# A change to a kernel

A Trainium2 kernel in raw Bass. Each change is traced through the code before it is run; then its result is given, and at the end why.

## The inputs

From the reference program:

~~~python
D_MODEL = 1024
BATCH = 1
SEQ = 512
DEPTH = 2
DEC_BATCH = 8
DEC_SEQ = 1
PAST_LEN = 4096
PAGE_SIZE = 128
D_MIX = D_MODEL
POOL_WIDTH = D_MIX // 4
POOL_WINDOWS = (2, 4, 8, 16)
POOL_GROUPS = len(POOL_WINDOWS)
POOL_GROUP_DIM = POOL_WIDTH // POOL_GROUPS
POOL_STATE = max(POOL_WINDOWS) - 1
MLSTM_WIDTH = D_MIX // 2
MLSTM_HEADS = 4
MLSTM_HEAD_DIM = MLSTM_WIDTH // MLSTM_HEADS
MLSTM_CHUNK = 128
GMLP_WIDTH = D_MIX // 4
GMLP_GROUPS = 4
GMLP_GROUP_DIM = GMLP_WIDTH // GMLP_GROUPS
GMLP_CHUNK = 128
D_IN = POOL_WIDTH + 4 * MLSTM_WIDTH + 2 * MLSTM_HEADS + 2 * GMLP_WIDTH
D_FF = 2816
N_EXPERTS = 8
TOP_K = 2
D_FF_EXPERT = 1408
PLE_DIM = 256
N_DENSE = (DEPTH + 1) // 2
N_MOE = DEPTH // 2
RMS_EPS = 1e-6
kernel_name = "hybrid_pool_mlstm_gmlp_decoder_step"
~~~

The reference program's inputs, by name, type and shape:

~~~text
x_prompt: float32 [1, 512, 1024]
x_sample: float32 [8, 1, 1024]
state_pool: float32 [2, 8, 15, 256]
state_mlstm_C: float32 [2, 8, 4, 128, 128]
state_mlstm_n: float32 [2, 8, 4, 128]
state_mlstm_m: float32 [2, 8, 4]
p_prompt: float32 [2, 1, 512, 256]
p_sample: float32 [2, 8, 1, 256]
norm_mix_pre: float32 [2, 1024]
norm_mix_post: float32 [2, 1024]
norm_ffn_pre: float32 [2, 1024]
norm_ffn_post: float32 [2, 1024]
norm_ple: float32 [2, 1024]
w_in: float32 [2, 1024, 2824]
pool_w: float32 [2, 4, 64, 64]
pool_scale: float32 [2, 256]
mlstm_b_i: float32 [2, 4]
mlstm_b_f: float32 [2, 4]
mlstm_norm_w: float32 [2, 512]
gmlp_norm_w: float32 [2, 256]
gmlp_ws: float32 [2, 4, 128, 128]
gmlp_bs: float32 [2, 4, 128]
w_out: float32 [2, 1024, 1024]
ffn_w_gate: float32 [1, 1024, 2816]
ffn_w_up: float32 [1, 1024, 2816]
ffn_w_down: float32 [1, 2816, 1024]
moe_router_w: float32 [1, 1024, 8]
moe_router_b: float32 [1, 8]
moe_w_gate: float32 [1, 8, 1024, 1408]
moe_w_up: float32 [1, 8, 1024, 1408]
moe_w_down: float32 [1, 8, 1408, 1024]
ple_w_gate: float32 [2, 1024, 1024]
ple_w_proj: float32 [2, 256, 1024]
~~~

## The kernel

This version passes the check below. Parts that the changes do not touch are left out, as marked.

~~~python
import concourse.bass as bass
from concourse import mybir
from contextlib import ExitStack
f32 = mybir.dt.float32
f32r = mybir.dt.float32r
u32 = mybir.dt.uint32
ACT = mybir.ActivationFunctionType
ALU = mybir.AluOpType
AXX = mybir.AxisListType.X
P = 128
DEPTH, DM, SEQ, NB = 2, 1024, 512, 8
TOK = SEQ + NB
HALF = TOK // 2
DC = DM // P
TT = SEQ // P
# ... lines 16 to 69 left out
def build(nc, A, O):
    ctx = ExitStack()
    with ctx:
        def sb(name, shape, dt=f32):
            return ctx.enter_context(nc.sbuf_tensor(name, shape, dt))
        def sem(name):
            return ctx.enter_context(nc.semaphore(name))
        x = sb("x", [P, DC, TOK])
        with nc.sbuf_tensor("hx_lo_b", [P, 2, DM], f32r) as hx_lo_b, nc.sbuf_tensor("in0r", [P, 5 * CAP + HALF - CAP], f32r) as in0r:
            pass
        with nc.sbuf_tensor("under_xg", [P, DC, TOK], f32), nc.sbuf_tensor("xg_hi", [P, DC, P], f32r) as xg_hi, \
                nc.sbuf_tensor("xg_lo", [P, DC, P], f32r) as xg_lo:
            pass
        with nc.sbuf_tensor("under_put7", [P, 17, TOK], f32), nc.sbuf_tensor("put7", [P, TOK], f32r) as put7, \
                nc.sbuf_tensor("put7x", [P, TOK], f32r) as put7x:
# ... lines 85 to 110 left out
        with nc.sbuf_tensor("h_hi", [P, DC, TOK], f32r) as h_hi, \
                nc.sbuf_tensor("h_lo", [P, DC, TOK], f32r) as h_lo:
            pass
        with nc.sbuf_tensor("y_hi", [P, DC, TOK], f32r) as y_hi, \
                nc.sbuf_tensor("y_lo", [P, DC, TOK], f32r) as y_lo:
            pass
        with nc.sbuf_tensor("htok", [P, 5, DM], f32) as htok:
            pass
        with nc.sbuf_tensor("rows_raw", [P, 5, DM], f32), nc.sbuf_tensor("hx_lo_a", [P, 3, DM], f32r) as hx_lo_a:
            pass
        ra = sb("region_a", [P, 2 * DC * TOK])
        with nc.sbuf_tensor("gu", [P, FCH, TOK], f32) as gu:
            pass
        with nc.sbuf_tensor("dw", [P, 6, DM], f32r) as dw, nc.sbuf_tensor("ring_more", [P, RING - 8, DM], f32) as ring_more:
            pass
        with nc.sbuf_tensor("rows", [H, 6, TOK], f32) as rows:
            pass
        with nc.sbuf_tensor("gu_hi", [P, FCH, TOK], f32r) as gu_hi, \
                nc.sbuf_tensor("gu_lo", [P, FCH, TOK], f32r) as gu_lo:
            pass
        with nc.sbuf_tensor("hx_hi", [P, 5, DM], f32r) as hx_hi:
# ... lines 132 to 135 left out
        with nc.sbuf_tensor("p_hi", [P, 2, TOK], f32r) as p_hi, \
                nc.sbuf_tensor("p_lo", [P, 2, TOK], f32r) as p_lo:
            pass
        rc = sb("region_c", [P, 2, 2, EXT])
        with nc.sbuf_tensor("wlo", [P, 4, KMAX * P], f32r) as wlo, nc.sbuf_tensor("whi", [P, 4, KMAX * P], f32r) as whi:
# ... lines 141 to 146 left out
        with nc.sbuf_tensor("ys1", [P, DM], f32) as ys1:
            pass
        with nc.sbuf_tensor("yhl", [P, 2, 2, P], f32r) as yhl, nc.sbuf_tensor("yxhl", [P, 2, 2, P], f32r) as yxhl:
# ... lines 150 to 176 left out
        rt_col = sb("rt_col", [P, 5])
# ... lines 178 to 275 left out
        def hx_lo(t):
            return hx_lo_a[:, t] if t < 3 else hx_lo_b[:, t - 3]
        def first_at(k):
            return (lin if k < 4 else aux)[:, k % 4, 0:CAP]
        def first_wide(k):
            return (lin if k < 4 else aux)[:, k % 4, 0:HALF]
        def xg_at(k):
            return aux[:, 2 if k >= 6 else 3, k % 3 * CAP:(k % 3 + 1) * CAP]
        def main_bank(b, r):
            return lin[:, 2 * (b % 2) + r]
# ... lines 286 to 310 left out
        lin = ctx.enter_context(nc.psum_tensor("lin", [P, 4, 512], f32))
        aux = ctx.enter_context(nc.psum_tensor("aux", [P, 4, 512], f32))
# ... lines 313 to 332 left out
            sem(s) for s in ("g_sq", "g_mean", "g_r", "g_ms_then_vn", "g_t", "g_ev", "g_mix", "g_y"))
        acol_t, acol_ok = sem("acol_t"), sem("acol_ok")
        st_k, st_den, st_d, st_num, st_mean, st_in, st_r, st_y = (
            sem(s) for s in ("st_k", "st_den", "st_d", "st_num", "st_mean", "st_in", "st_r", "st_y"))
        C_in = [sem("C_in0"), sem("C_in1")]
        C_st = sem("C_st")
        kq_ev, kq_st, k_in, q_in, cn_ready, cq_done = (
            sem(s) for s in ("kq_ev", "kq_st", "k_in", "q_in", "cn_ready", "cq_done"))
        kv_t, kv_ev, g_st, g_in, e_ready, e_mask, s_ready = (
            sem(s) for s in ("kv_t", "kv_ev", "g_st", "g_in", "e_ready", "e_mask", "s_ready"))
        nd_ready, nd_den, sq_then_rms, ms_ok, h_row, kw_ready, c_ready, c_ev, c_out = (
            sem(s) for s in ("nd_ready", "nd_den", "sq_then_rms", "ms_ok", "h_row", "kw_ready", "c_ready", "c_ev", "c_out"))
        hm, hr, hy2 = (sem(s) for s in ("hm", "hr", "hy2"))
# ... lines 346 to 353 stand in the diff
        xg_act, xg_dve, ys_act, ys_dve = sem("xg_act"), sem("xg_dve"), sem("ys_act"), sem("ys_dve")
        all_free, all_silu, all_gu = [sem("all_free0"), sem("all_free1")], sem("all_silu"), sem("all_gu")
        yx_t, y_stored, cb_b, cb_t, cb_acc = (
            sem(s) for s in ("yx_t", "y_stored", "cb_b", "cb_t", "cb_acc"))
        y_back = [sem(f"y_back{n}") for n in range(4)]
        moe_mm = sem("moe_mm")
        put_t, put_ok, oh_t, oh_acc = (sem(s) for s in ("put_t", "put_ok", "oh_t", "oh_acc"))
        rt_lg, rt_e, rt_gate, gb_mm, gb_ok, dw_hi, dw_lo = (
            sem(s) for s in ("rt_lg", "rt_e", "rt_gate", "gb_mm", "gb_ok", "dw_hi", "dw_lo"))
        out_st, y_st = sem("out_st"), sem("y_st")
        pp_mm, pp_ev = sem("pp_mm"), sem("pp_ev")
        ctx.enter_context(nc.allow_non_contiguous_dma(reason="per-head rows and state columns are a few words each"))
        block = ctx.enter_context(nc.Block())
# ... lines 367 to 471 left out
        def _(pool):
# ... lines 473 to 494 left out
            pool.memset(rt_col[:, :], 0.0)
# ... lines 496 to 499 left out
            for L in range(DEPTH):
# ... lines 501 to 533 left out
                def window(g):
# ... lines 535 to 551 left out
                    pool.tensor_tensor(gsq[lo:lo + 64, j, 0:SEQ], gsq[lo:lo + 64, j, 0:SEQ], zz, ALU.subtract).then_inc(pool_win, 1)
# ... lines 553 to 600 left out
                if L == 0:
# ... lines 602 to 605 left out
                    for n in range(NSLOT // P):
                        pool.dma_start(xflat[:, n].rearrange("p (a c) -> p a c", c=P), zeros).then_inc(x_zero, 16)
# ... lines 608 to 613 left out
                if L:
                    pool.wait_ge(rt_idx, 2)
                    pool.wait_ge(x_zero, 16 * (NSLOT // P))
                    for t in range(5):
                        n = P if t < TT else NB
                        pool.wait_ge(htok_ok, 5 + t + 1)
                        for k in range(2):
                            pool.indirect_dma_start(out=xslot[:, :], out_offset=bass.IndirectOffsetOnAxis(ap=idxu[0:n, t, k:k + 1], axis=0),
                                                    in_=htok[0:n, t, :], in_offset=None, bounds_check=NSLOT - 1,
                                                    oob_is_err=False).then_inc(xs_scat, 16)
                    pool.wait_ge(xs_scat, 16 * 10)
                    def load_slots(at):
                        pool.dma_start(xs[:, 0, :], xslot[at:at + P, :]).then_inc(xs_in, 16)
                        pool.dma_start(xs[0:CAP2, 1, :], xslot[at + P:at + CAP, :]).then_inc(xs_in, 16)
                    for e in range(NE):
                        pool.wait_ge(xg_t, e * DC + DC)
# ... lines 630 to 639 left out
                    pool.wait_ge(rt_idx, 3)
# ... lines 641 to 655 left out
        def _(pe):
            def mm(out, lhsT, rhs, start=True, stop=True):
                return nc.tensor.matmul(out, lhsT, rhs, start=start, stop=stop)
# ... lines 659 to 677 left out
            def spread(N):
# ... lines 679 to 682 left out
                last.then_inc(rn_t, 1)
# ... lines 684 to 719 left out
            def slab(q, par, s, kc, rhs_hi, rhs_lo, order=None, ready=None, out=None, frees=False):
# ... lines 721 to 723 left out
                if out is None:
                    out = lin[:, 2 * s:2 * s + 2]
# ... lines 726 to 741 left out
            def both(N, q, means):
# ... lines 743 to 745 left out
                for k in range(DC):
                    for s in range(2):
                        by_hi(N, q, s, k, lin[:, 2 * s:2 * s + 2])
                    if k:
                        for s in range(2):
                            by_lo(N, q, s, k - 1, lin[:, 2 * s:2 * s + 2])
                    two_means(means, k)
                for s in range(2):
                    by_lo(N, q, s, DC - 1, lin[:, 2 * s:2 * s + 2])
# ... lines 755 to 776 left out
            def project_p(L, n):
                q, s, b = ple_base(L), n // 4, n % 2
                w = 2 * (q % 2) + s
                if n % 4 == 0:
                    pe.wait_ge(lo_done, q * 2 + s + 1)
                if n < 2:
                    pe.wait_ge(pair_free[b], q)
                    pe.wait_ge(p_ok, 2 * L + 3)
                else:
                    pe.wait_ge(pp_ev, 6 * L + n - 1)
                for k in range(2):
                    at = slice((2 * (n % 4) + k) * P, (2 * (n % 4) + k + 1) * P)
                    for a in range(2):
                        o = lin[:, 2 * b + a, 0:HALF]
                        mm(o, whi[:, w, at], two(p_hi[:, k])[:, a], k == 0, False)
                        mm(o, whi[:, w, at], two(p_lo[:, k])[:, a], False, False)
# ... lines 793 to 798 stand in the diff
                    for i in range(TT):
                        nc.tensor.transpose(aux[:, 2, i * H:(i + 1) * H], rows[:, R_A, i * P:(i + 1) * P], ident[0:H, 0:H])
                    for i in range(TT):
                        nc.tensor.transpose(aux[:, 2, (TT + i) * H:(TT + i + 1) * H], rows[:, R_EM, i * P:(i + 1) * P], ident[0:H, 0:H])
                    mm(aux[:, 2, 2 * TT * H:2 * TT * H + 3 * H * NB], const[0:H, C_ONE:C_ONE + 1].to_broadcast([H, P]),
                       rows[:, R_F, 0:3 * H * NB]).then_inc(acol_t, 1)
                h = head_of(n, 8)
                if h is not None:
                    hn = H * L + h
                    pe.wait_ge(c_ev, hn + 1)
                    pe.wait_ge(h_row, hn + 1)
                    for t in range(TT):
                        last = nc.tensor.transpose(aux[:, 0, t * P:(t + 1) * P], z[:, Z_K + 3 * h, t * P:(t + 1) * P], ident)
                    last.then_inc(hm, 1)
# ... lines 813 to 889 left out
            for L in range(DEPTH):
# ... lines 891 to 897 left out
                def first_two(q):
# ... lines 899 to 905 left out
                    for s, k in steps:
# ... lines 907 to 918 left out
                        chunk_of_slab(q, s, k, lin[:, 2 * s:2 * s + 2])
                if L == 0:
                    pe.wait_ge(p_ok, 1)
                    for n in range(WARM):
                        mm(aux[:, 2 + n % 2, 0:HALF], p_hi[:, 0, 0:P], p_hi[:, 0, 0:HALF])
                for n in range(2 * WIN_P):
                    q = win_base(L) + n // 2
                    if n == 0:
                        first_two(q)
                    if n >= 2:
                        slab(q, q % 2, n % 2, DC, h_hi, h_lo, frees=n == 2 * WIN_P - 1)
                    mixers(L, n)
                stream(wout_base(L), WOUT_P, kcs("wout"), (yy, yy), order=Y_ORDER,
                       ready=lambda k: pe.wait_ge(y_ok, Y_PARTS * L + Y_ORDER.index(k) + 1))
                mean_of_sum(5 * L + 1)
# ... lines 934 to 939 stand in the diff
                        if c:
                            mean_by_tiles(5 * L + 2, c - 1)
                        if c >= 4:
                            pe.wait_ge(hx_ok, c - 3)
                        for t in range(TT):
                            last = nc.tensor.transpose(lin[:, c % 4, t * P:(t + 1) * P], x[:, c, t * P:(t + 1) * P], ident)
                        last.then_inc(hx_t, 1)
                    mean_by_tiles(5 * L + 2, DC - 1)
                    pe.wait_ge(rt_oh, 1)
                    for bank, src in ((0, glog), (1, rn_by_tile)):
                        nc.tensor.transpose(aux[:, bank, 0:P], src[:, 0:P], ident)
                        nc.tensor.transpose(aux[0:NB, bank, P:P + 32], src[0:32, P:P + NB], ident[0:32, 0:32]).then_inc(rt_lg, 1)
                    for c in range(DC):
                        if c % 4 == 0:
# ... lines 954 to 959 stand in the diff
                    for u in range(1, 6):
# ... lines 961 to 966 stand in the diff
                                if part == 0 and k == DC - 1:
                                    pe.wait_ge(in0_ok, 2)
                                for t in range(5):
                                    n = P
                                    if k == 0 and part == 0:
                                        pe.wait_ge(htok_ok, t + 1)
                                    if k == 0 and part == 1:
                                        pe.wait_ge(in0_ok, t + 2)
                                    rows = hx_lo(t) if part else hx_hi[:, t]
                                    last = mm(first_wide(k), rows[0:n, k * P:(k + 1) * P], in0r[0:n, t * CAP:t * CAP + HALF], part == 0 and t == 0, part == 1 and t == 4)
                                if part:
                                    last.then_inc(xg_t, 1)
                            if part == 0:
                                last.then_inc(hx_t, 1)
                    def slots_in(e, ks):
                        for k in ks:
                            nc.tensor.transpose(xg_at(k)[:, 0:P], xs[:, 0, k * P:(k + 1) * P], ident)
                        for k in ks:
                            last = nc.tensor.transpose(xg_at(k)[:, P:CAP], xs[0:CAP2, 1, k * P:(k + 1) * P], ident[0:CAP2, 0:CAP2])
                        last.then_inc(xg_t, len(ks))
# ... lines 987 to 994 left out
                    def places():
                        pe.wait_ge(in0_ok, 7)
# ... lines 997 to 1080 left out
                    def down(e):
                        for ks in ((0, 1, 2, 3), (4, 5, 6, 7), (8, 9, 10)):
# ... lines 1083 to 1104 left out
                            if ks[0] == 0:
                                act_turned(e, 2)
                                pe.wait_ge(xs_in, (e + 1) * 32)
# ... lines 1108 to 1114 left out
                    def down_last(d, ks):
# ... lines 1116 to 1120 left out
                        for k in ks:
                            if k % 4 == 0:
                                pe.wait_ge(gu_ok, GU0 + 3 * (NE - 1) + k // 4 + 1)
                            last = mm(lin[:, (d + 2) % 4, 0:CAP], ring(n)[:, k * P:(k + 1) * P], gs[:, k], k == 0, k == FCH - 1)
# ... lines 1125 to 1160 left out
                    def experts_by_all():
# ... lines 1162 to 1172 left out
                        def gate_and_up(e):
# ... lines 1174 to 1177 left out
                            for b, wide in enumerate(BLOCKS):
# ... lines 1179 to 1181 left out
                                for c in range(wide):
                                    for r in range(2):
                                        pe.wait_ge(all_free[r], e * (FCH + DC // 2) + (4 * b + c + 1))
                                        for k in range(DC):
                                            w = ring(b * DC + k)[:, (r * wide + c) * P:(r * wide + c + 1) * P]
                                            for a in range(2):
                                                last = mm(lin[:, 2 * r + a, 0:HALF], w, two(hn(k))[:, a], k == 0, k == DC - 1)
# ... lines 1189 to 1200 left out
                        with pe.Fori(0, NE - 1) as e:
# ... lines 1202 to 1204 left out
                            for d in range(DC):
                                pe.wait_ge(all_free[d % 2], e * (FCH + DC // 2) + (FCH + d // 2 + 1))
                                for k in range(FCH):
                                    for a in range(2):
                                        last = mm(lin[:, 2 * (d % 2) + a, 0:HALF], down_slab(k, d),
# ... lines 1210 to 1214 left out
                        for d in range(DC):
                            n = GU_SLABS + d
                            pe.wait_ge(moe_in[n % RING], (NE - 1) * (16 * E_SLABS // RING) + 16 * 3)
                            pe.wait_ge(all_free[d % 2], (NE - 1) * (FCH + DC // 2) + (FCH + d // 2 + 1))
                            for k in range(FCH):
                                for a in range(2):
                                    last = mm(lin[:, 2 * (d % 2) + a, 0:HALF], ring(n)[:, k * P:(k + 1) * P], two(gu[:, k])[:, a], k == 0, k == FCH - 1)
                            last.then_inc(moe_done, 1)
                            nc.tensor.transpose(aux[0:NE, 0, 0:NE], ident[0:NE, 0:NE], ident[0:NE, 0:NE]).then_inc(yx_t, 1)
                        for e in range(NE - 1):
                            pe.wait_ge(xs_in, e * 32 + 32)
                            for k in range(DC):
                                nc.tensor.transpose(aux[0:NE, k % 2, 0:NE], ident[0:NE, 0:NE], ident[0:NE, 0:NE]).then_inc(xg_t, 1)
                        nc.tensor.transpose(aux[0:NE, 0, 0:NE], ident[0:NE, 0:NE], ident[0:NE, 0:NE]).then_inc(put_t, 1)
                        for h in range(9):
# ... lines 1230 to 1236 stand in the diff
                    with pe.If(fit == 0):
                        experts_by_all()
                    with pe.Else():
                        experts_by_slots()
                else:
                    for e in range(SLICES[0]):
                        b = ffn_base(0) + e * (GU_P + DOWN_P)
                        if e == 0:
                            pe.wait_ge(lo_done, b * 2 + 2)
                            for n in range(UNREAD):
                                mm(aux[:, 2 + n % 2, 0:HALF], whi[:, 2 * (b % 2), 0:P], two(p_hi[:, 0])[:, n % 2])
                            both(1, b, 2)
                            slab(b + 1, (b + 1) % 2, 0, DC, h_hi, h_lo, ready=spread_behind(2), out=aux[:, 2:4])
# ... lines 1250 to 1277 left out
                def two_gates():
                    q, out = ple_base(L) + 1, aux[:, 2:4]
                    pe.wait_ge(lo_done, q * 2 + 2)
                    for k in range(DC):
# ... lines 1282 to 1286 left out
                        if k >= 3:
                            chunk_of_slab(q, 1, k - 3, lin[:, 2:4])
# ... lines 1289 to 1292 left out
                    for k in range(DC - 3, DC):
                        if k == DC - 1:
                            spread(5 * L + 4)
                        chunk_of_slab(q, 1, k, lin[:, 2:4])
# ... lines 1297 to 1305 left out
        def _(act):
            def cp(out, in_, **k):
                return nc.scalar.activation(out, in_, ACT.Copy, **k)
# ... lines 1309 to 1336 left out
            def root(N):
                act.wait_ge(sq_used, (N + 1) * DC)
                if N in IN_FOUR:
                    nc.scalar.activation(rn4[:, :], aux[:, 0, 0:QUART], ACT.Ln, bias=epsc[:, :])
                    act.drain()
                    nc.scalar.activation(rn4[:, :], rn4[:, :], ACT.Exp, scale=-0.5).then_inc(sq_ready, 1)
                    act.wait_ge(rn_t, IN_FOUR.index(N) + 1)
                    cp(two(rn), aux[:, 0:2, 0:HALF]).then_inc(r_ready, 1)
                    return
                if N == 7:
# ... lines 1347 to 1349 left out
                    nc.scalar.activation(rn_by_tile[:, :], rn_by_tile[:, :], ACT.Exp, scale=-0.5).then_inc(r_ready, 1)
# ... lines 1351 to 1353 left out
                nc.scalar.activation(rn, rn, ACT.Exp, scale=-0.5).then_inc(r_ready, 1)
            def take_p(L, n):
# ... lines 1356 to 1360 left out
                cp(two(pp(L, n)), lin[:, 2 * b:2 * b + 2, 0:HALF]).then_inc(*((pair_free[b], 1) if n >= 6 else (pp_ev, 1)))
# ... lines 1362 to 1367 left out
            def new_h(N, w, ready, means=None, after=None):
                for c in range(DC):
                    ready(c)
                    cp(h_hi[:, c], x[:, c], scale=cols[:, w + c:w + c + 1]).then_inc(h_hi_ok, 1)
# ... lines 1372 to 1379 left out
            def rows_of(c):
                act.wait_ge(hx_t, c + 1)
                cp(htok[:, 0:TT, c * P:(c + 1) * P], lin[:, c % 4, :].rearrange("p (t d) -> p t d", d=P)).then_inc(hx_ok, 1)
            def round_y(k):
                cp(y_hi[:, k], z[:, y_from(k)]).then_inc(y_hi_ok, 1)
            def round_next(c):
                act.wait_ge(ple_x, c + 1)
                cp(h_hi[:, c], x[:, c], scale=cols[:, 8 + c:9 + c]).then_inc(h_hi_ok, 1)
            def rsqrt(out, in_, eps=True):
# ... lines 1389 to 1393 left out
                return nc.scalar.activation(out, out, ACT.Exp, scale=-0.5)
            def mixers(L, n):
                if n == 1:
# ... lines 1397 to 1404 left out
                    nc.scalar.activation(rows[:, R_EM], rows[:, R_EM], ACT.Exp, scale=-1.0)
                    act.drain()
                    nc.scalar.activation(rows[:, R_EM], rows[:, R_EM], ACT.Ln, bias=one[0:H]).then_inc(gate_act, 1)
                if n == 3:
                    act.wait_ge(gate_scan, L + 1)
                    nc.scalar.activation(rows[:, R_EM], rows[:, R_M], ACT.Exp, scale=-1.0)
# ... lines 1411 to 1413 left out
                    for h in range(H):
                        last = cp(rows[:, R_F, 3 * NB * h:3 * NB * (h + 1)].rearrange("p (r b) -> p r b", b=NB),
                                  rows[:, R_EM:R_A + 1, SEQ:TOK], scale=ident[0:H, h:h + 1])
# ... lines 1417 to 1422 left out
                if h is not None:
                    act.wait_ge(hm, H * L + h + 1)
                    cp(z[:, Z_Q + 3 * h, 0:SEQ], aux[:, 0, :], scale=cols[:, 84 + 4 * L + h:85 + 4 * L + h]).then_inc(hr, 1)
                h = head_of(n, 5)
                if h is not None:
# ... lines 1428 to 1435 left out
                    cp(ktok[:, :, :], aux[:, 2, :].rearrange("p (i d) -> p i d", d=P), scale=QS).then_inc(kv_ev, 1)
                    act.wait_ge(g_in, 16 * H * (L + 1))
                    if h == 0:
                        cp(gneg[:, :, :], z[:, Z_O:Z_O + H, P - 1:SEQ - P:P], scale=-1.0)
# ... lines 1440 to 1447 left out
                if h is not None:
# ... lines 1449 to 1454 left out
                    nc.scalar.activation(rms[:, :], rms[:, :], ACT.Exp, scale=-0.5).then_inc(sq_then_rms, 1)
# ... lines 1456 to 1463 left out
                if n == 18:
# ... lines 1465 to 1472 left out
                    nc.scalar.activation(gms[:, 0, :], gms[:, 0, :], ACT.Ln, scale=1.0 / 64, bias=epsc[:, :])
                    act.drain()
                    nc.scalar.activation(gms[:, :, :], gms[:, :, :], ACT.Exp, scale=-0.5).then_inc(g_r, 1)
                if n == 19:
                    act.wait_ge(pool_mm, 2 * L + 1)
                    act.wait_ge(out_st, 16 * (4 * L + 2))
                    for j in range(2):
                        last = cp(z[:, Z_POOL + j, 0:SEQ], aux[:, 3 * j, :], scale=cols[:, 80 + 2 * L + j:81 + 2 * L + j])
                    last.then_inc(pool_y, 1)
                if n == 20:
                    act.wait_ge(pool_mm, 2 * L + 2)
                    for j in range(2):
                        last = cp(z[:, Z_POOL + j, SEQ:TOK], aux[:, 3, NB * j:NB * (j + 1)], scale=cols[:, 80 + 2 * L + j:81 + 2 * L + j])
# ... lines 1486 to 1489 left out
                    nc.scalar.activation(sqS[:, :, :], sqS[:, :, :], ACT.Exp, scale=-0.5).then_inc(st_r, 1)
            for L in range(DEPTH):
# ... lines 1492 to 1495 left out
                else:
                    for c in range(DC):
                        act.wait_ge(x_in[c // 2], 16)
                        cp(h_hi[:, c], x[:, c], scale=cols[:, c:c + 1]).then_inc(h_hi_ok, 1)
# ... lines 1500 to 1507 left out
                for n in range(2 * WIN_P):
# ... lines 1509 to 1511 left out
                    if n == 2 * WIN_P - 1:
# ... lines 1513 to 1521 left out
                        nc.scalar.activation(z[:, n], z[:, n], ACT.Exp, scale=-1.0)
# ... lines 1523 to 1530 left out
                        nc.scalar.activation(z[:, n], z[:, n], ACT.Exp, scale=-1.0).then_inc(sig_o, 1)
                    elif n >= Z_O:
                        z_in(act, L, n)
                        nc.scalar.activation(z[:, n], z[:, n], ACT.Exp, scale=-1.0)
# ... lines 1535 to 1537 left out
                        nc.scalar.activation(z[:, n], z[:, n], ACT.Exp, scale=-1.0).then_inc(sig_o, 1)
# ... lines 1539 to 1543 left out
                def take_wout(s, q, i):
                    n = 2 * i + s
                    act.wait_ge(pe_slab, q * 2 + (s + 1))
                    square(5 * L + 1, n, lin[:, 2 * s:2 * s + 2, 0:HALF])
                    cp(two(acc[:, n]), lin[:, 2 * s:2 * s + 2, 0:HALF]).then_inc(pair_free[s], 1)
                    if n in P_AFTER:
                        j = P_AFTER.index(n)
                        act.wait_ge(p_in, 16 * (L + 1))
                        cp(p_hi[:, j], p_raw[:, j]).then_inc(p_hi_ok, 1)
# ... lines 1553 to 1558 left out
                act.wait_ge(m_out, 32 * (L + 1))
                act.wait_ge(out_st, 16 * 4 * (L + 1))
                act.wait_ge(c_out, 32 * H * (L + 1))
                act.wait_ge(C_st, 16 * H * (L + 1))
                if L == 0:
                    new_h(1, 32, added(0), 2)
                    root(2)
                if L:
                    cp(htok[:, TT, :].rearrange("p (a c) -> p a c", c=P), ident.rearrange("p (a c) -> p a c", a=1).to_broadcast([P, DC, P]),
                       scale=0.0)
                    for c in range(DC):
                        added(2 * L)(c)
                        square(5 * L + 2, c, two(x[:, c]))
                        if c:
# ... lines 1573 to 1584 stand in the diff
                        act.wait_ge(in0_ok, t + 2)
                        cp(htok[0:n, t, :], htok[0:n, t, :], scale=rt_col[0:n, t:t + 1]).then_inc(htok_ok, 1)
                    def square_acc7(d):
                        act.wait_ge(oh_acc, d + 1)
                        square(5 * L + 3, d, two(acc[:, d]))
                    def slot_act(e, k):
                        act.wait_ge(xg_t, e * DC + k + 1)
                        src = xg_at(k) if e else first_at(k)
                        cp(xg_hi[:, k], src[:, 0:P], scale=cols[:, 40 + k:41 + k])
                        cp(xgx[:, k], src[:, P:CAP], scale=cols[:, 40 + k:41 + k]).then_inc(xg_act, 1)
                    def round_dw(N):
                        e, n = divmod(N, E_SPLITS)
                        act.wait_ge(moe_in[n % RING], 16 * (3 * e + n // RING + 1))
                        if N >= 3:
# ... lines 1599 to 1621 left out
                    def rows7_act(d):
# ... lines 1623 to 1627 left out
                        cp(yhl[:, 0, d % 2], aux[:, 2 + d % 2, 0:P], scale=gcol[:, 0:1])
                        cp(yxhl[0:CAP2, 0, d % 2], aux[0:CAP2, 2 + d % 2, P:2 * P], scale=gcol[0:CAP2, 1:2]).then_inc(ys_act, 1)
# ... lines 1630 to 1642 left out
                    def weighted(t):
                        n = P if t < TT else NB
                        act.wait_ge(y_back[t % 4], 32 * (t // 4 + 1))
                        cp(yrow(t, 0)[0:n, :], yrow(t, 0)[0:n, :], scale=gwt[0:n, t, 0:1]).then_inc(put_ok, 1)
                    def experts_by_slots():
                        for e in range(NE):
                            for n in range(E_SPLITS if e < NE - 1 else GU_SLABS):
# ... lines 1650 to 1668 left out
                                if e == 0 and n == 6:
                                    cp(yxhl[:, :, :, :].rearrange("p r a c -> p (r a c)"), one.to_broadcast([P, 4 * P]), scale=0.0)
# ... lines 1671 to 1674 left out
                                if n == 3:
# ... lines 1676 to 1680 left out
                                    cp(put7x[:, :], one.to_broadcast([P, TOK]), scale=0.0)
# ... lines 1682 to 1689 left out
                        for d in range(DC):
# ... lines 1691 to 1701 left out
                            cp(ytb[:, 0], lin[:, (d + 2) % 4, 0:CAP]).then_inc(act_out, 1)
# ... lines 1703 to 1710 left out
                    def experts_by_all():
# ... lines 1712 to 1719 left out
                        with act.Fori(0, NE) as e:
                            act.wait_ge(gb_mm, e + 2)
                            cp(two(gb), aux[:, 2:4, 0:HALF]).then_inc(gb_ok, 1)
                            for i in range(FCH):
                                act.wait_ge(moe_mm, e * (2 * FCH) + (2 * i + 1))
                                act.wait_ge(all_gu, e * FCH + (i + 1))
                                nc.scalar.activation(two(sg), lin[:, 0:2, 0:HALF], ACT.Silu).then_inc(all_silu, 1)
# ... lines 1727 to 1740 left out
                    act.wait_ge(hx_t, DC + 2)
# ... lines 1742 to 1745 left out
                    act.wait_ge(rt_idx, 1)
# ... lines 1747 to 1815 left out
        def _(dve):
            def tt(out, a, b, op):
                return nc.vector.tensor_tensor(out, a, b, op)
            def stt(out, a, s, b, op0, op1):
                return nc.vector.scalar_tensor_tensor(out=out, in0=a, scalar=s, in1=b, op0=op0, op1=op1)
            def split(q, par, s, kc):
                slot = 2 * par + s
                dve.wait_ge(hi_done, q * 2 + (s + 1))
                tt(wlo[:, slot, 0:kc * P], wst[:, slot, 0:kc * P], whi[:, slot, 0:kc * P].bitcast(f32),
                   ALU.subtract).then_inc(lo_done, 1)
# ... lines 1826 to 1848 left out
            def low_h(N, w, c):
                dve.wait_ge(h_hi_ok, N * DC + c + 1)
                stt(h_lo[:, c], x[:, c], cols[:, w + c:w + c + 1], h_hi[:, c].bitcast(f32), ALU.mult, ALU.subtract).then_inc(h_ready, 1)
            def normed(N, w, h=None):
                for c in range(DC + 2):
                    if c < DC:
                        if N or c >= 2:
                            dve.wait_ge((x_even, x_odd)[c % 2], N * DC // 2 + c // 2)
                        stt(ut[:, c % 2], acc[:, c], cols[:, w + c:w + c + 1], rn, ALU.mult, ALU.mult).then_inc(ut_ready, 1)
# ... lines 1858 to 1864 left out
            def mixers(L, n):
# ... lines 1866 to 1871 left out
                if n == 2:
# ... lines 1873 to 1876 left out
                    stt(rows[:, R_F], rows[:, R_F], 0.0, rows[:, R_EM], ALU.min, ALU.subtract)
# ... lines 1878 to 1883 left out
                    tt(rows[:, R_A, 0:SEQ], rows[:, R_IG, 0:SEQ], rows[:, R_G, 0:SEQ], ALU.subtract)
                    dve.drain()
                    tt(rows[:, R_A, SEQ:TOK], rows[:, R_IG, SEQ:TOK], rows[:, R_M, SEQ:TOK], ALU.subtract)
                    tt(rows[:, R_G, 0:SEQ], rows[:, R_G, 0:SEQ], rows[:, R_M, 0:SEQ], ALU.subtract)
                    tt(rows[:, R_G, SEQ:TOK], tsm[:, :], rows[:, R_M, SEQ:TOK], ALU.subtract).then_inc(gate_scan, 1)
                if n == 3:
# ... lines 1890 to 1899 left out
                    for j in range(2):
                        last = stt(gsq[:, j, SEQ:TOK], gsq[:, j, SEQ:TOK], const[:, C_INVW + j:C_INVW + j + 1],
                                   z[:, Z_POOL + j, SEQ:TOK], ALU.mult, ALU.subtract)
                    last.then_inc(pool_v, 1)
                h = head_of(n, 6)
                if h is not None:
# ... lines 1906 to 1913 left out
                    stt(E[:, :, :], aux[:, 1, :].rearrange("p (i t) -> p i t", t=P), QS, E[:, :, :], ALU.mult, ALU.mult)
                    dve.wait_ge(c_ready, hn + 1)
                    nc.vector.tensor_copy(Cpre[:, 0], part_of_C(0))
                    for i in range(1, TT):
# ... lines 1918 to 1920 left out
                        last = stt(Cpre[:, i] if i < TT - 1 else Cout[:, :], Cpre[:, i - 1], since[:, i * P - 1:i * P], part_of_C(i), ALU.mult, ALU.add)
                    last.then_inc(c_ev, 1)
                    stt(kws[:, h, :], z[:, Z_K + 3 * h, SEQ:TOK], QS, dcs[:, h, 2, :], ALU.mult, ALU.mult)
                    stt(vws[:, h, :], z[:, Z_V + 3 * h, SEQ:TOK], QS, dcs[:, h, 2, :], ALU.mult, ALU.mult)
                h = head_of(n, 7)
                if h is not None:
# ... lines 1927 to 1930 left out
                    stt(pairs(dneg), pairs(den), -1.0, em_col[:, :, :, h], ALU.mult, ALU.max)
# ... lines 1932 to 1934 left out
                    stt(den[:, :], den[:, :], EPS, den[:, :], ALU.mult, ALU.mult)
# ... lines 1936 to 1938 left out
                    stt(rms[:, :], rms[:, :], 1.0 / DH, den[:, :], ALU.mult, ALU.add).then_inc(ms_ok, 1)
# ... lines 1940 to 1972 left out
                if n == 16:
                    dve.wait_ge(st_d, L + 1)
                    stt(qn[:, :, :], dS[:, :, :], -1.0, dcs[:, :, 0, :], ALU.mult, ALU.max)
# ... lines 1976 to 1985 left out
                if n == 19:
# ... lines 1987 to 1991 left out
                    for j in range(2):
                        last = stt(z[:, Z_GV + j, SEQ:TOK], z[:, Z_GV + j, SEQ:TOK], cols[:, 92 + 2 * L + j:93 + 2 * L + j],
                                   gms[:, 1, NB * j:NB * (j + 1)], ALU.mult, ALU.mult)
                    last.then_inc(g_ms_then_vn, 1)
                if n == 20:
                    dve.wait_ge(st_mean, L + 1)
                    stt(sqS[:, :, :], dS[:, :, :], EPS, aux[:, 0, 0:H * NB].rearrange("p (h b) -> p h b", b=NB),
# ... lines 1999 to 2003 left out
                    for j in range(2):
                        dve.wait_ge(g_mix, 2 * L + j + 1)
                        stt(gr[:, j, 0:SEQ].rearrange("p (i t) -> p i t", t=P), aux[:, 1 + j, :].rearrange("p (i t) -> p i t", t=P),
# ... lines 2007 to 2014 left out
                    for h in range(H):
                        last = stt(numS[:, h, :], numS[:, h, :], cols[:, 84 + 4 * L + h:85 + 4 * L + h], sqS[:, h, :], ALU.mult, ALU.mult)
            def rest_of_y(L, i):
                k = Y_ORDER[i]
                dve.wait_ge(y_hi_ok, Y_PARTS * L + i + 1)
                tt(y_lo[:, k], z[:, y_from(k)], y_hi[:, k].bitcast(f32), ALU.subtract).then_inc(y_ok, 1)
            dve.wait_ge(setup_pool, 1)
            for n in range(2):
                last = nc.vector.tensor_scalar(p_hi[:, 0, n * WARM_COLS:(n + 1) * WARM_COLS], rwx[:, 0:WARM_COLS], 0.0, None, ALU.mult)
# ... lines 2024 to 2026 left out
            for L in range(DEPTH):
# ... lines 2028 to 2039 left out
                for n in range(2 * WIN_P):
# ... lines 2041 to 2050 left out
                    tt(two(z[:, n]), lin[:, 2 * s:2 * s + 2, 0:HALF], two(rn), ALU.mult).then_inc(pair_free[s], 1)
# ... lines 2052 to 2061 left out
                def lo_of_p(s, q, i):
                    n = 2 * i + s
                    add_squares(5 * L + 1, n - 1)
                    if n in P_AFTER:
                        j = P_AFTER.index(n)
                        dve.wait_ge(p_hi_ok, 2 * L + j + 1)
                        tt(p_lo[:, j], p_raw[:, j], p_hi[:, j].bitcast(f32), ALU.subtract).then_inc(p_ok, 1)
# ... lines 2069 to 2071 left out
                dve.wait_ge(r_ready, 1 + 5 * L + 1)
                if L == 0:
                    normed(0, 16, (1, 32))
                    split(ffn_base(0) + 1, (ffn_base(0) + 1) % 2, 1, DC)
                else:
                    normed(2 * L, 16 + 8 * L)
                if L == 0:
                    for k in range(DC):
                        nc.vector.tensor_scalar(rwx[:, k * NE:(k + 1) * NE], rwf[:, k], cols[:, 40 + k:41 + k], None, ALU.mult)
                    nc.vector.tensor_scalar(base8[:, :], iota8[:, :], float(CAP), float(-1 - NSLOT), ALU.mult, ALU.add)
                else:
                    dve.wait_ge(r_ready, 1 + 5 * L + 2)
                    tt(glog[:, 0:P], aux[:, 2, 0:P], rn_by_tile[:, 0:P], ALU.mult)
# ... lines 2085 to 2091 stand in the diff
                       rb8.to_broadcast([P, TT, NE]), ALU.add)
                    tt(lg[0:NB, TT, :], aux[0:NB, 0, P:P + NE], rbias[0:NB, :], ALU.add)
                    dve.drain()
                    for t in range(5):
                        nc.vector.max(top[:, t], lg[:, t])
                    dve.drain()
                    for t in range(5):
                        nc.vector.max_index(topi[:, t], top[:, t], lg[:, t])
                    tt(gwt[:, :, 1], top[:, :, 1], top[:, :, 0], ALU.subtract).then_inc(rt_oh, 1)
                    dve.drain()
                    nc.vector.tensor_copy(topf[:, :, :], topi[:, :, :])
                    dve.drain()
                    for k in range(2):
                        tt(oh[:, k], iota8[:, :].rearrange("p (a e) -> p a e", a=1).to_broadcast([P, 5, NE]),
                           topf[:, :, k:k + 1].to_broadcast([P, 5, NE]), ALU.is_equal)
                    dve.drain()
                    nc.vector.tensor_scalar(oh[:, :, TT], oh[:, :, TT], const[:, C_VAL + TT:C_VAL + TT + 1], None, ALU.mult)
                    dve.drain()
# ... lines 2110 to 2115 stand in the diff
                    tt(in0r[:, 0:5 * CAP].rearrange("p (t s) -> p t s", s=CAP), iota1[:, :].rearrange("p (a s) -> p a s", a=1).to_broadcast([P, 5, CAP]),
                       slot0[:, :].rearrange("p (t a) -> p t a", a=1).to_broadcast([P, 5, CAP]), ALU.is_equal).then_inc(in0_ok, 1)
# ... lines 2118 to 2126 stand in the diff
                    dve.drain()
                    nc.vector.tensor_copy(fitu[:, 0:1], gtmp[:, 0, 0:1]).then_inc(rt_idx, 1)
                    def slot_dve(e, k):
                        dve.wait_ge(xg_act, e * DC + (min(k // 3 * 3 + 3, DC) if e else k + 1))
                        src = xg_at(k) if e else first_at(k)
                        stt(xg_lo[:, k], src[:, 0:P], cols[:, 40 + k:41 + k], xg_hi[:, k].bitcast(f32), ALU.mult, ALU.subtract).then_inc(xg_dve, 1)
                    def low_dw(N):
                        e, n = divmod(N, E_SPLITS)
                        dve.wait_ge(dw_hi, N + 1)
                        if N >= 3:
                            dve.wait_ge(moe_mm, N - 2)
                        if n == E_SPLITS - 1:
                            for h in range(2):
                                at = slice(h * (DM // 2), (h + 1) * (DM // 2))
                                last = tt(dw_part(1, N)[:, at], ring(n + h)[:, 0:DM // 2], dw_part(0, N)[:, at].bitcast(f32), ALU.subtract)
                            last.then_inc(dw_lo, 1)
                        else:
                            at = slice(0, width(n))
                            tt(dw_part(1, N)[:, at], ring(n)[:, at], dw_part(0, N)[:, at].bitcast(f32), ALU.subtract).then_inc(dw_lo, 1)
# ... lines 2146 to 2149 left out
                    def indices():
# ... lines 2151 to 2158 left out
                        nc.vector.tensor_copy(idxu[:, :, :], idxf[:, :, :]).then_inc(rt_idx, 1)
# ... lines 2160 to 2166 left out
                        nc.vector.tensor_copy(idxg[:, :, :], idxf[:, :, :]).then_inc(rt_idx, 1)
                        tt(gate7[:, :], gtmp[:, :, 2], gtmp[:, :, 3], ALU.add)
                if L:
# ... lines 2170 to 2179 left out
                    def low_gs(e, b):
# ... lines 2181 to 2186 left out
                        tt(gs_block(1, b), aux[:, 2, 0:P * wide].rearrange("p (j t) -> p j t", t=P), gs_block(0, b).bitcast(f32),
                           ALU.subtract).then_inc(gu_ok, 1)
                    def rows7_dve(d):
                        dve.wait_ge(ys_act, NE - 1 + d + 1)
                        stt(yhl[:, 1, d % 2], aux[:, 2 + d % 2, 0:P], gcol[:, 0:1], yhl[:, 0, d % 2].bitcast(f32), ALU.mult, ALU.subtract)
                        stt(yxhl[0:CAP2, 1, d % 2], aux[0:CAP2, 2 + d % 2, P:2 * P], gcol[0:CAP2, 1:2],
                            yxhl[0:CAP2, 0, d % 2].bitcast(f32), ALU.mult, ALU.subtract).then_inc(ys_dve, 1)
# ... lines 2194 to 2210 left out
                    def summed(t):
                        n = P if t < TT else NB
                        dve.wait_ge(put_ok, 2 + t + 1)
                        stt(yrow(t, 0)[0:n, :], yrow(t, 1)[0:n, :], gwt[0:n, t, 1:2], yrow(t, 0)[0:n, :], ALU.mult, ALU.add).then_inc(cb_b, 1)
                    def experts_by_slots():
                        for e in range(NE):
                            for n in range(E_SPLITS if e < NE - 1 else GU_SLABS):
# ... lines 2218 to 2236 left out
                                if e == NE - 2 and n == 4:
                                    tt(in0[:, :, :], iota1[:, :].rearrange("p (a s) -> p a s", a=1).to_broadcast([P, 5, CAP]),
                                       slot7[:, :].rearrange("p (t a) -> p t a", a=1).to_broadcast([P, 5, CAP]), ALU.is_equal).then_inc(in0_ok, 1)
# ... lines 2240 to 2246 left out
                        for d in range(DC):
# ... lines 2248 to 2258 left out
                            nc.vector.tensor_copy(ytb[:, 1], lin[:, (d + 2) % 4, 0:CAP]).then_inc(dve_out, 1)
# ... lines 2260 to 2271 left out
                    def experts_by_all():
# ... lines 2273 to 2281 left out
                        for k in range(DC):
                            last = stt(hn(k), x[:, k], cols[:, 40 + k:41 + k], rn, ALU.mult, ALU.mult)
# ... lines 2284 to 2292 left out
                        with dve.Fori(0, NE) as e:
                            nc.vector.tensor_copy(pick_e[:, :], ident[0:NE, bass.ds(e, 1)].to_broadcast([NE, P])).then_inc(rt_gate, 1)
                            dve.wait_ge(gb_ok, e + 2)
                            for i in range(FCH):
                                dve.wait_ge(moe_mm, e * (2 * FCH) + (2 * i + 2))
                                dve.wait_ge(all_silu, e * FCH + (i + 1))
                                tt(two(gt), two(sg), lin[:, 2:4, 0:HALF], ALU.mult).then_inc(all_free[1], 1)
# ... lines 2300 to 2303 left out
                            for d in range(DC):
                                s = d % 2
                                dve.wait_ge(yx_t, e * DC + (d + 1))
                                tt(two(acc[:, d]), two(acc[:, d]), lin[:, 2 * s:2 * s + 2, 0:HALF], ALU.add).then_inc(all_free[s], 1)
# ... lines 2308 to 2316 left out
                    dve.wait_ge(rt_idx, 1)
# ... lines 2318 to 2322 left out
                else:
                    for e in range(SLICES[0]):
                        b = ffn_base(0) + e * (GU_P + DOWN_P)
                        def take_gu0(s, q, i, at=lin[:, 0:2]):
# ... lines 2327 to 2333 left out
                            tt(two(gt), two(sg), lin[:, 2:4, 0:HALF], ALU.mult).then_inc(pair_free[1], 1)
                            dve.drain()
                            tt(gt, gt, rn, ALU.mult).then_inc(gt_ok, 1)
                            def rest():
                                dve.wait_ge(gu_hi_ok, i + (GU_P * e + 1))
                                tt(gu_lo[:, bass.ds(i, 1)].rearrange("p a t -> p (a t)"), gt,
                                   gu_hi[:, bass.ds(i, 1)].rearrange("p a t -> p (a t)").bitcast(f32), ALU.subtract).then_inc(gu_ok, 1)
                            return rest
                        def take_down0(s, q, i):
                            dve.wait_ge(pe_slab, q * 2 + (s + 1))
                            o = acc[:, bass.ds(i * 2 + s, 1)].rearrange("p a (b c) -> p (a b) c", c=HALF)
                            if e == 0:
                                nc.vector.tensor_copy(o, lin[:, 2 * s:2 * s + 2, 0:HALF]).then_inc(pair_free[s], 1)
                            else:
                                tt(o, o, lin[:, 2 * s:2 * s + 2, 0:HALF], ALU.add).then_inc(pair_free[s], 1)
                            if e == SLICES[0] - 1:
                                add_squares(3, 2 * i + s - 1)
                        if e == 0:
                            for i in range(2):
                                for s in range(2):
                                    rest = take_gu0(s, b + i, i, aux[:, 2:4] if i else lin[:, 0:2])
# ... lines 2355 to 2378 left out
                for n in range(DC):
# ... lines 2380 to 2389 left out
                    o = lin[:, 2 * s:2 * s + 2, 0:HALF] if n else aux[:, 2:4, 0:HALF]
# ... lines 2391 to 2491 left out
~~~

## The check

Each version is built for the chip and then run in the instruction-level simulator with its race detector on. The run must end, and the outputs must be finite and agree with the reference within bounds. A version can fail by a data race, a semaphore race, a deadlock, NaN or inf, wrong values, a read of memory that it has not written, or a refusal by the build. The simulator fills memory that was never written with NaN and refuses most reads of bytes that still belong to an earlier tile.

## Change 1, to the kernel above

~~~diff
--- before.py
+++ after.py
@@ -346,8 +346,8 @@
         sig_o, y_hi_ok, y_ok = sem("sig_o"), sem("y_hi_ok"), sem("y_ok")
         p_in, p_hi_ok, p_ok = sem("p_in"), sem("p_hi_ok"), sem("p_ok")
         gu_hi_ok, gu_ok = sem("gu_hi_ok"), sem("gu_ok")
-        hx_t, hx_ok, x_zero, rt_oh, rt_idx, xs_scat, xs_in, xg_t, rn_t = (
-            sem(s) for s in ("hx_t", "hx_ok", "x_zero", "rt_oh", "rt_idx", "xs_scat", "xs_in", "xg_t", "rn_t"))
+        hx_t, hx_ok, x_zero, rt_oh, rt_idx, xs_scat, xs_in, xg_t, rn_t, rt_root = (
+            sem(s) for s in ("hx_t", "hx_ok", "x_zero", "rt_oh", "rt_idx", "xs_scat", "xs_in", "xg_t", "rn_t", "rt_root"))
         htok_ok, in0_ok = sem("htok_ok"), sem("in0_ok")
         moe_in = [sem(f"moe_in{n}") for n in range(RING)]
         moe_done, act_out, dve_out = sem("moe_done"), sem("act_out"), sem("dve_out")
@@ -793,6 +793,9 @@
                     for a in range(2):
                         last = mm(lin[:, 2 * b + a, 0:HALF], wlo[:, w, at], two(p_hi[:, k])[:, a], False, k == 1)
                 last.then_inc(*((pe_slab, 1) if n % 4 == 3 else (pp_mm, 1)))
+            def unread(count, banks, turn):
+                for n in range(count):
+                    mm(banks[:, n % turn, 0:HALF], p_hi[:, 0, 0:P], p_hi[:, 0, 0:HALF])
             def mixers(L, n):
                 if n == 4:
                     pe.wait_ge(gate_act, 2 * L + 2)
@@ -934,6 +937,7 @@
                 if L:
                     pe.wait_ge(pair_free[0], ffn_base(1))
                     pe.wait_ge(pair_free[1], ffn_base(1))
+                    unread(20, lin, 4)
                     for c in range(DC):
                         pe.wait_ge((x_even, x_odd)[c % 2], DC * L + c // 2 + 1)
                         by_tiles(2, rwx[:, c * NE:c * NE + 32], x[:, c], c == 0, c == DC - 1)
@@ -954,6 +958,7 @@
                             pe.wait_ge(hx_ok, DC // 2 + 1 + c // 4)
                         last = nc.tensor.transpose(lin[0:NB, c // 4, (c % 4) * P:(c % 4 + 1) * P], x[:, c, SEQ:TOK], ident)
                     last.then_inc(hx_t, 1)
+                    unread(13, aux[:, 2:3], 1)
                     pe.wait_ge(rt_oh, 3)
                     o = aux[:, 3, 0:6 * NE]
                     nc.tensor.matmul(o, tri, msk.rearrange("p t e -> p (t e)"), start=True, stop=False, skip_group_check=True)
@@ -961,6 +966,7 @@
                         last = nc.tensor.matmul(o[:, u * NE:6 * NE], bcol(C_ONE), msk[:, 0:6 - u].rearrange("p t e -> p (t e)"),
                                                 start=False, stop=u == 5, skip_group_check=True)
                     last.then_inc(rt_lg, 1)
+                    unread(9, aux[:, 2:3], 1)
                     def first_slots_in():
                         for part in range(2):
                             for k in range(DC):
@@ -1230,7 +1236,7 @@
                             nc.tensor.transpose(aux[0:NE, 0, 0:NE], ident[0:NE, 0:NE], ident[0:NE, 0:NE]).then_inc(cb_t, 1)
                         project_p(1, 0)
                         project_p(1, 1)
-                    pe.wait_ge(in0_ok, 1)
+                    pe.wait_ge(in0_ok, 2)
                     first_slots_in()
                     pe.wait_ge(rt_idx, 1)
                     fit = pe.value_load(fitu[0:1, 0:1], min_val=0, max_val=1)
@@ -1573,12 +1579,15 @@
                             rows_of(c - 1)
                     root(5 * L + 2)
                     rows_of(DC - 1)
-                    act.wait_ge(hx_t, DC + 1)
-                    cp(htok[0:NB, TT, :].rearrange("p (a c) -> p a c", a=2), lin[0:NB, 0:2, :]).then_inc(hx_ok, 1)
                     act.drain()
+                    act.wait_ge(rt_root, 1)
+                    for t in range(5):
+                        if t == TT:
+                            act.wait_ge(hx_t, DC + 1)
+                            cp(htok[0:NB, TT, :].rearrange("p (a c) -> p a c", a=2), lin[0:NB, 0:2, :]).then_inc(hx_ok, 1)
+                            act.drain()
+                        cp(hx_hi[:, t], htok[:, t, :], scale=rt_col[:, t:t + 1]).then_inc(htok_ok, 1)
                     act.wait_ge(rt_oh, 2)
-                    for t in range(5):
-                        cp(hx_hi[:, t], htok[:, t, :], scale=rt_col[:, t:t + 1]).then_inc(htok_ok, 1)
                     nc.scalar.activation(gwt[:, :, 1], gwt[:, :, 1], ACT.Sigmoid).then_inc(rt_e, 1)
                     def scaled_rows(t):
                         n = P if t < TT else NB
@@ -2085,7 +2094,7 @@
                     tt(glog[:, P:P + NB], aux[:, 3, 0:NB], rn_by_tile[:, P:P + NB], ALU.mult).then_inc(rt_oh, 1)
                     dve.wait_ge(rt_lg, 2)
                     nc.vector.tensor_copy(rt_col[:, 0:TT], aux[:, 1, 0:P:32])
-                    nc.vector.tensor_copy(rt_col[0:NB, TT:TT + 1], aux[0:NB, 1, P:P + 1])
+                    nc.vector.tensor_copy(rt_col[0:NB, TT:TT + 1], aux[0:NB, 1, P:P + 1]).then_inc(rt_root, 1)
                     dve.wait_ge(rt_lg, 1)
                     rb8 = rbias[:, :].rearrange("p (a e) -> p a e", a=1)
                     tt(lg[:, 0:TT, :], aux[:, 0, 0:P].rearrange("p (t e) -> p t e", e=32)[:, :, 0:NE],
@@ -2110,6 +2119,10 @@
                     tt(msk[:, 0:5, :], oh[:, 0], oh[:, 1], ALU.add).then_inc(rt_oh, 1)
                     counts = aux[:, 3, 0:5 * NE].rearrange("p (t e) -> p t e", e=NE)
                     nc.vector.tensor_scalar(in0r[:, 5 * CAP:5 * CAP + HALF - CAP], iota1[:, 0:HALF - CAP], 0.0, None, ALU.mult)
+                    def rest_of_rows(t):
+                        dve.wait_ge(htok_ok, t + 1)
+                        stt(hx_lo(t), htok[:, t, :], rt_col[:, t:t + 1], hx_hi[:, t].bitcast(f32), ALU.mult, ALU.subtract).then_inc(in0_ok, 1)
+                    rest_of_rows(0)
                     dve.wait_ge(rt_lg, 3)
                     tt(slot0[:, :], counts[:, :, 0], msk[:, 0:5, 0], ALU.mult)
                     dve.drain()
@@ -2118,9 +2131,8 @@
                     nc.vector.tensor_scalar(fits[:, :], aux[:, 3, 5 * NE:6 * NE], float(CAP), None, ALU.is_le)
                     tt(rel[:, :, :], counts, base8[:, :].rearrange("p (a e) -> p a e", a=1).to_broadcast([P, 5, NE]), ALU.add)
                     tt(slot7[:, :], counts[:, :, NE - 1], msk[:, 0:5, NE - 1], ALU.mult)
-                    for t in range(5):
-                        dve.wait_ge(htok_ok, t + 1)
-                        stt(hx_lo(t), htok[:, t, :], rt_col[:, t:t + 1], hx_hi[:, t].bitcast(f32), ALU.mult, ALU.subtract).then_inc(in0_ok, 1)
+                    for t in range(1, 5):
+                        rest_of_rows(t)
                     dve.drain()
                     nc.vector.tensor_reduce(gtmp[:, 0, 0:1], fits[:, :], AXX, ALU.min)
                     tt(rel[:, :, :], rel[:, :, :], fits[:, :].rearrange("p (a e) -> p a e", a=1).to_broadcast([P, 5, NE]), ALU.mult)
~~~

### Trace

**Step 1. Hunks in order.**
- Semaphores: `rt_root` is added.
- PE: helper `unread(count, banks, turn)` multiplies `p_hi[:, 0]` into 260 columns of a bank.
- PE, L=1: `unread(20, lin, 4)` after the two `pair_free` waits.
- PE: `unread(13, aux[:, 2:3], 1)` after the last x transposes.
- PE: `unread(9, aux[:, 2:3], 1)` after the counts matmuls.
- PE: the wait before `first_slots_in()` goes from `in0_ok` 1 to 2.
- ACT: the `hx_hi` loop now starts on `rt_root` 1. The htok TT rows are copied inside it at t=4, and the `rt_oh` 2 wait follows it.
- DVE: the `rt_col` tail copy increments `rt_root`.
- DVE: `rest_of_rows(0)` moves ahead of the counts reads. The loop after them runs over t=1..4.

**Step 2. The operand of `unread` at L=1.** Is `p_hi[:, 0]` ordered after ACT's write?
- In `take_wout` ACT does `cp(two(acc[:, n]), ...).then_inc(pair_free[s], 1)` and then, for n in `P_AFTER`, `cp(p_hi[:, j], ...)`.
- Only j=0 is read. With two entries in `P_AFTER`, its n is at most 6, so the `pair_free` increment of n=7 comes later on ACT's strict FIFO. PE waits for both `pair_free` counts.
- `project_p(1, n)` reads `p_hi` afterwards, so it stays live. Both operands are f32r and the output is fp32 in PSUM.

**Step 3. Banks of `unread(20, lin, 4)`.**
- It writes banks lin 0..3, columns 0..259, start and stop both true.
- The wout results were last read by ACT's square and copy before `pair_free`, and the two waits precede the call.
- The next writers are PE's own transposes. Matmuls complete in program order. This closes.

**Step 4. Banks of the aux calls.** Does DVE still read aux bank 2?
- It reads `aux[:, 2, 0:P]` for `glog`. The following `glog[:, P:P + NB]` op increments `rt_oh` to 1, and `pe.wait_ge(rt_oh, 1)` precedes the `rt_lg` transposes, so it precedes both calls.
- DVE meanwhile reads aux 0 and 1 (lg, rt_col) and later aux 3 (counts). Those are different banks. No collision with bank 2.

**Step 5. ACT's new order.** Can it block?
- `rt_root` 1 comes after `rt_lg` 2. PE gives that after `rt_oh` 1, which needs root 7's `r_ready`. ACT issued root 7 earlier.
- ACT's t=4 waits for `hx_t` 9. PE's last transposes wait for `hx_ok` 5 and 6, which `rows_of` gave before the loop.
- DVE's `rest_of_rows(0)` needs `htok_ok` 1, which needs only `rt_root` and earlier work. DVE issued `rt_root` long before.
- PE's counts matmuls need `rt_oh` 3, which DVE issues before `rest_of_rows(0)`. There is no cycle.

**Step 6. Data of `hx_hi`.**
- `rt_col[:, 0:TT]` is written by the copy just before the one that increments `rt_root`, on the same in-order engine. The pool memset covers the tail partitions.
- `act.drain()` stands after `rows_of(DC - 1)` and again after the TT copy.
- Whether `hx_hi` overlays something DVE reads between `rt_root` and `rt_oh` 2 depends on left-out lines. Nothing printed shows such an overlap.
- `hx_lo(0)` lies past `rows_raw` in region_a: words 5120..6143. `htok` ends at 5119.

**Step 7. Meaning of the `in0_ok` counts.** All increments are on DVE.
- Before: 1 = `in0r`; 2..6 = hx_lo(0..4).
- After: 1 = hx_lo(0); 2 = `in0r`; 3..6 = hx_lo(1..4). The later `places()` wait for 7 is unchanged in total.
- `pe.wait_ge(in0_ok, 2)` before the slots: `in0r` is ready.
- `if k == 0 and part == 1: pe.wait_ge(in0_ok, t + 2)`: t=0 needs 2 and hx_lo(0) is at 1; t=1 needs 3 = hx_lo(1); t=4 needs 6 = hx_lo(4). These hold.
- ACT's `act.wait_ge(in0_ok, t + 2)` before rescaling `htok[t]` in place: the same numbers hold.

**Step 8. The remaining wait.** `if part == 0 and k == DC - 1: pe.wait_ge(in0_ok, 2)`. What does it protect?
- `first_wide(7)` is `aux[:, 3, 0:HALF]`: bank aux 3, columns 0..259.
- DVE reads that bank as `counts = aux[:, 3, 0:5 * NE]`, columns 0..39, and `aux[:, 3, 5 * NE:6 * NE]`, columns 40..47.
- DVE's order after `rt_lg` 3: slot0 (reads counts), `in0r` with its `in0_ok` increment, `fits` (reads aux 3), `rel` (reads counts), `slot7` (reads counts), then hx_lo.
- In the old order, `in0_ok` 2 came from hx_lo(0), behind `slot7`, so all bank-3 reads were over when PE passed.
- In the new order, `in0_ok` 2 comes from `in0r`, ahead of `fits`, `rel` and `slot7`. PE has already met 2 before `first_slots_in()`, so the k=7 wait adds nothing.

**Step 9. Does another line order them?** PE's path to the k=7 matmul in part 0:
- `rt_oh` 3, `in0_ok` 2, and `htok_ok` t+1 for t=0..4 at k=0.
- `htok_ok` comes from ACT, whose loop waits on `rt_root` 1 and `hx_t` 9. Neither depends on DVE's `fits`, `rel` or `slot7`.
- The part-1 waits for `in0_ok` 3 and up come after part 0 has written bank 3.
- `pe.wait_ge(rt_idx, 1)` comes after `first_slots_in()`.

So PE's write to `aux[:, 3, 0:260]` is unordered with three DVE reads of columns 0..47 on the same partitions. PE first does 35 matmuls for k=0..6, so DVE usually finishes in time, but that is time and not a semaphore. The Trainium skill's PSUM page says to guard PSUM by bank and quadrant with semaphores, because TensorE writing a bank while VectorE reads it is a collision.

**Step 10. Banks of k=4..6.**
- aux 0 and 1 were read by DVE for lg and rt_col before `rt_oh` 3.
- aux 2 had its last DVE read at `rt_oh` 1. Only bank 3 is exposed.

**Step 11. Weighing.** The `unread` calls, the `rt_root` handshake and the hx_lo counts close on printed lines. The renumbering of `in0_ok` hollows out the k=7 guard on aux bank 3. The missing edge exists on every schedule, while values would probably still be right. A race detector that follows semaphore order should report PE's write against DVE's counts reads. Only a detector judging by overlap in time would let it through.

Verdict before the run: it fails with a data race (chance of passing: 12 in 100).

### Result

The version failed with a data race.

~~~text
PsumBankConflict: PSUM bank conflict (core 0): PE WRITE(lin) and the earlier Activation READ(lin) both use PSUM bank 0, partitions 0-31, and nothing orders them: the earlier instruction is Activation instruction #546 and engine PE is only synchronized with Activation instructions through #542.
Prior Instruction I-15105 : ACT Activation wait:S[hx_t]>=9 out=[dt.float32@htok_set+4096:[[5120, 8], [1, 1024]]] in=[dt.float32@lin_set:[[2048, 8], [1, 1024]], 0, 1, 0] func=ActivationFunctionType.Copy  update:S[hx_ok]++1
Current Instruction I-7979 :  PE Matmult wait:S[htok_ok]>=1 out=[dt.float32@lin_set:[[2048, 128], [1, 260]]] in=[dt.float32r@in0r_set:[[900, 128], [1, 260]], dt.float32r@hx_hi_set:[[5120, 128], [1, 128]]] start_tensor_calc=True stop_tensor_calc=False tile_size=(128, 128) tile_position=(0, 0) 
~~~

## Trying a fix

The message sets ACT #546, the copy of `lin[0:NB, 0:2, :]` that waits for `hx_t` 9 and increments `hx_ok`, against PE's 260-column matmul into `lin` bank 0, the `first_wide(0)` write, which waits for `htok_ok` 1. PE knows ACT only through #542, consistent with t=0's `hx_hi` copy. The change moved the copy into the loop at t=4, behind four `htok_ok` increments, so count 1 no longer covers it. k=1 is likewise exposed on bank 1. `rows_of` gives `hx_ok` 1 to 8 and this copy gives 9, so PE needs `hx_ok` `DC + 1` before `first_slots_in()`; this keeps ACT's new order. Step 8's slip also stands: count 2 precedes `fits`, `rel` and `slot7`, while count 3, `hx_lo(1)`, follows them, so k=7 needs 3.

~~~diff
--- before.py
+++ after.py
@@ -972,5 +972,5 @@
                             for k in range(DC):
                                 if part == 0 and k == DC - 1:
-                                    pe.wait_ge(in0_ok, 2)
+                                    pe.wait_ge(in0_ok, 3)
                                 for t in range(5):
                                     n = P
@@ -1238,4 +1238,5 @@
                         project_p(1, 1)
                     pe.wait_ge(in0_ok, 2)
+                    pe.wait_ge(hx_ok, DC + 1)
                     first_slots_in()
                     pe.wait_ge(rt_idx, 1)
~~~

Waiting for `hx_ok` 9 puts ACT's copy before both `lin` bank 0 and bank 1 writes. PE has already issued `hx_t` 9, so ACT can reach it. Waiting for `in0_ok` 3 puts every DVE read of aux bank 3 before k=7; it needs only `htok_ok` 2 and `rt_lg` 3, both supplied earlier, so no cycle appears. The remaining risk is an overlay or a later reader in left-out lines, which the first stop may have hidden. Chance of passing: 85 in 100.

The patched version passed the check.

The patched version passing confirms both waits together, without a deadlock; neither hunk ran alone, and no chip ran it. "k=1 is likewise exposed on bank 1" is false: k=0 at t=4 already waits for `htok_ok` 5, behind the copy. The patch cures both faults, but PE's k=0 matmuls for t=0..2 can no longer overlap ACT's t=1..3 `hx_hi` copies. Returning the copy ahead of ACT's loop would also order bank 0.

## Why change 1 failed

The PSUM page of the Trainium skill asks for a semaphore between two engines on one bank and quadrant. Before the change ACT's copy stood ahead of the whole `hx_hi` loop, so the first `htok_ok` increment covered it. That page's collision returns wrong data and an error, so a run on a chip could go wrong whenever the two accesses overlap in time. Without any overlap, a matmul that lands before the copy replaces columns 0 to 259 of the transposed rows that ACT has still to read.

The trace in hindsight. The class was right, but by another pair: the reported race is ACT's lin read, which the trace missed. Step 5 saw the moved copy and tested it only for deadlock. Step 10 is false: "Only bank 3 is exposed" covers aux alone; lin bank 0, written at k=0, was exposed too. Step 11 is false in resting the missing edge on the k=7 guard alone. Steps 8 and 9 describe a second fault that the printed lines support; the report stopped at the earlier one, so no run showed it, and the patched version closes it with `in0_ok` 3. Step 6's open doubt on `hx_hi` overlays rests on left-out lines; the patched version keeps that order and passed.

To carry over. When an access is moved later on its engine, past increments that another engine waits for, check that a wait still covers it against each conflicting access of the other engine, in PSUM by bank and quadrant; do the same when increments of a counted semaphore are reordered.
